# Gathered-expert side path: two expert rows per tile, dot products and scaling split between VectorE and ScalarE, final-norm rows loaded per block

A Trainium2 kernel in Tile, reviewed for correctness before it was run.

## The reference

~~~python
import math
import jax, jax.numpy as jnp
from jax import lax
import numpy as np
D_MODEL = 1024
BATCH = 1
SEQ = 1024
DEPTH = 1
MIX_WIDTH = D_MODEL
GM_WIDTH = MIX_WIDTH // 2
GM_HEADS = 4
GM_HEAD_DIM = GM_WIDTH // GM_HEADS
CHUNK = 128
SSM_WIDTH = MIX_WIDTH - GM_WIDTH
SSM_GROUP = 16
SSM_GROUPS = SSM_WIDTH // SSM_GROUP
SSM_STATE = 64
IN_WIDTH = 2 * GM_WIDTH + SSM_WIDTH
PEER_HEADS = 8
PEER_NKEYS = 128
PEER_EXPERTS = PEER_NKEYS * PEER_NKEYS
PEER_TOPK = 16
PEER_DKEY = 128
PEER_BLOCK = 128
N_MOD = 6
EPS = 1e-6
kernel_name = "hybrid_gmlp_s5_peer_adaln_block"
def _rmsnorm(x, g):
    xf = x.astype(jnp.float32)
    y = xf * lax.rsqrt(jnp.mean(xf * xf, axis=-1, keepdims=True) + EPS)
    return (y * g.astype(jnp.float32)).astype(x.dtype)
def _layernorm(x, g, b):
    xf = x.astype(jnp.float32)
    mu = jnp.mean(xf, axis=-1, keepdims=True)
    var = jnp.mean(jnp.square(xf - mu), axis=-1, keepdims=True)
    y = (xf - mu) * lax.rsqrt(var + EPS)
    return (y * g.astype(jnp.float32) + b.astype(jnp.float32)).astype(x.dtype)
def _sgu(zu, zv, ln_g, ln_b, w_s, b_s):
    u = jax.nn.gelu(zu)
    v = _layernorm(jax.nn.gelu(zv), ln_g, ln_b)
    bsz, seq, _ = v.shape
    vc = v.reshape(bsz, seq // CHUNK, CHUNK, GM_HEADS, GM_HEAD_DIM)
    mask = jnp.tril(jnp.ones((CHUNK, CHUNK), dtype=w_s.dtype))
    mixed = jnp.einsum('hij,bnjhd->bnihd', w_s * mask, vc)
    mixed = mixed + jnp.transpose(b_s)[:, :, None]
    return u * mixed.reshape(bsz, seq, GM_WIDTH)
def _ssm_combine(e1, e2):
    a1, b1 = e1
    a2, b2 = e2
    return a1 * a2, a2 * b1 + b2
def _s5(u, a_re, a_im, log_dt, b_re, b_im, c_re, c_im, d_skip, w_glu, b_glu):
    f32 = jnp.float32
    bsz, seq, _ = u.shape
    lam = lax.complex(jnp.minimum(a_re.astype(f32), -1e-4), a_im.astype(f32))
    delta = jnp.exp(log_dt.astype(f32))[:, None]
    a_bar = jnp.exp(lam * delta)
    b_mat = lax.complex(b_re.astype(f32), b_im.astype(f32))
    b_bar = ((a_bar - 1.0) / lam)[:, :, None] * b_mat
    c_mat = lax.complex(c_re.astype(f32), c_im.astype(f32))
    ug = u.astype(f32).reshape(bsz, seq, SSM_GROUPS, SSM_GROUP)
    def one_sequence(us):
        bu = jnp.einsum('gph,sgh->sgp', b_bar, us.astype(jnp.complex64))
        a = jnp.broadcast_to(a_bar, bu.shape)
        _, states = lax.associative_scan(_ssm_combine, (a, bu), axis=0)
        return jnp.einsum('ghp,sgp->sgh', c_mat, states).real
    y = lax.map(one_sequence, ug) + d_skip.astype(f32) * ug
    y = jax.nn.gelu(y.reshape(bsz, seq, SSM_WIDTH))
    y = y * jax.nn.sigmoid(y @ w_glu.astype(f32) + b_glu.astype(f32))
    return y.astype(u.dtype)
def _peer(h, w_q, keys, u_tab, v_tab):
    f32 = jnp.float32
    bsz, seq, dm = h.shape
    hb = h.reshape(-1, PEER_BLOCK, dm)
    def block(t):
        tb = t.shape[0]
        q = (t @ w_q).reshape(tb, PEER_HEADS, 2, PEER_DKEY // 2)
        s = jnp.einsum('thcd,hckd->thck', q.astype(f32), keys.astype(f32))
        top_s, top_i = lax.top_k(s, PEER_TOPK)
        cand_s = (top_s[:, :, 0, :, None] + top_s[:, :, 1, None, :]).reshape(tb, PEER_HEADS, -1)
        cand_i = (top_i[:, :, 0, :, None] * PEER_NKEYS + top_i[:, :, 1, None, :]).reshape(tb, PEER_HEADS, -1)
        best_s, pos = lax.top_k(cand_s, PEER_TOPK)
        idx = jnp.take_along_axis(cand_i, pos, axis=-1)
        g = jax.nn.softmax(best_s, axis=-1)
        act = jax.nn.gelu(jnp.einsum('thkd,td->thk', u_tab[idx], t).astype(f32))
        w = (g * act).astype(t.dtype)
        return jnp.einsum('thk,thkd->td', w, v_tab[idx])
    return lax.map(block, hb).reshape(bsz, seq, dm)
def setup_inputs(seed: int = 0) -> dict:
    key = jax.random.key(seed)
    ks = jax.random.split(key, 32)
    f32 = jnp.float32
    def nrm(k, shape, scale):
        return jax.random.normal(k, shape, f32) * scale
    L = DEPTH
    n_idx = jnp.arange(SSM_STATE, dtype=f32)
    a_im = jnp.broadcast_to(math.pi * n_idx, (L, SSM_GROUPS, SSM_STATE)) + nrm(ks[11], (L, SSM_GROUPS, SSM_STATE), 0.01)
    a_re = -0.5 + nrm(ks[10], (L, SSM_GROUPS, SSM_STATE), 0.01)
    log_dt = jax.random.uniform(ks[12], (L, SSM_GROUPS), f32, math.log(1e-3), math.log(1e-1))
    return {
        "x": nrm(ks[0], (BATCH, SEQ, D_MODEL), 1.0),
        "c": nrm(ks[1], (BATCH, D_MODEL), 1.0),
        "w_ada": nrm(ks[2], (L, D_MODEL, N_MOD * D_MODEL), 0.5 * D_MODEL ** -0.5),
        "b_ada": nrm(ks[3], (L, N_MOD * D_MODEL), 0.02),
        "g_mix": 1.0 + nrm(ks[4], (L, D_MODEL), 0.02),
        "w_in": nrm(ks[5], (L, D_MODEL, IN_WIDTH), D_MODEL ** -0.5),
        "sgu_ln_g": 1.0 + nrm(ks[6], (L, GM_WIDTH), 0.02),
        "sgu_ln_b": nrm(ks[7], (L, GM_WIDTH), 0.02),
        "w_s": nrm(ks[8], (L, GM_HEADS, CHUNK, CHUNK), CHUNK ** -0.5),
        "b_s": 1.0 + nrm(ks[9], (L, GM_HEADS, CHUNK), 0.02),
        "ssm_a_re": a_re,
        "ssm_a_im": a_im,
        "ssm_log_dt": log_dt,
        "ssm_b_re": nrm(ks[13], (L, SSM_GROUPS, SSM_STATE, SSM_GROUP), (2 * SSM_GROUP) ** -0.5),
        "ssm_b_im": nrm(ks[14], (L, SSM_GROUPS, SSM_STATE, SSM_GROUP), (2 * SSM_GROUP) ** -0.5),
        "ssm_c_re": nrm(ks[15], (L, SSM_GROUPS, SSM_GROUP, SSM_STATE), 2.0 * SSM_STATE ** -0.5),
        "ssm_c_im": nrm(ks[16], (L, SSM_GROUPS, SSM_GROUP, SSM_STATE), 2.0 * SSM_STATE ** -0.5),
        "ssm_d": nrm(ks[17], (L, SSM_GROUPS, SSM_GROUP), 0.5),
        "w_glu": nrm(ks[18], (L, SSM_WIDTH, SSM_WIDTH), SSM_WIDTH ** -0.5),
        "b_glu": nrm(ks[19], (L, SSM_WIDTH), 0.02),
        "w_out": nrm(ks[20], (L, MIX_WIDTH, D_MODEL), MIX_WIDTH ** -0.5),
        "g_ffn": 1.0 + nrm(ks[21], (L, D_MODEL), 0.02),
        "w_q": nrm(ks[22], (L, D_MODEL, PEER_HEADS * PEER_DKEY), D_MODEL ** -0.5),
        "peer_keys": nrm(ks[23], (L, PEER_HEADS, 2, PEER_NKEYS, PEER_DKEY // 2), (PEER_DKEY // 2) ** -0.5),
        "peer_u": nrm(ks[24], (L, PEER_EXPERTS, D_MODEL), D_MODEL ** -0.5),
        "peer_v": nrm(ks[25], (L, PEER_EXPERTS, D_MODEL), PEER_HEADS ** -0.5),
        "g_final": 1.0 + nrm(ks[26], (D_MODEL,), 0.02),
    }
def reference(x, c, w_ada, b_ada, g_mix, w_in, sgu_ln_g, sgu_ln_b, w_s, b_s,
              ssm_a_re, ssm_a_im, ssm_log_dt, ssm_b_re, ssm_b_im, ssm_c_re, ssm_c_im,
              ssm_d, w_glu, b_glu, w_out, g_ffn, w_q, peer_keys, peer_u, peer_v, g_final):
    cond = jax.nn.silu(c)
    for l in range(DEPTH):
        mod = cond @ w_ada[l] + b_ada[l]
        sh1, sc1, gt1, sh2, sc2, gt2 = jnp.split(mod[:, None, :], N_MOD, axis=-1)
        h = _rmsnorm(x, g_mix[l]) * (1.0 + sc1) + sh1
        z = h @ w_in[l]
        zu = z[..., :GM_WIDTH]
        zv = z[..., GM_WIDTH:2 * GM_WIDTH]
        zs = z[..., 2 * GM_WIDTH:]
        y_gm = _sgu(zu, zv, sgu_ln_g[l], sgu_ln_b[l], w_s[l], b_s[l])
        y_ssm = _s5(zs, ssm_a_re[l], ssm_a_im[l], ssm_log_dt[l], ssm_b_re[l], ssm_b_im[l],
                    ssm_c_re[l], ssm_c_im[l], ssm_d[l], w_glu[l], b_glu[l])
        y = jnp.concatenate([y_gm, y_ssm], axis=-1) @ w_out[l]
        x = x + gt1 * y
        h2 = _rmsnorm(x, g_ffn[l]) * (1.0 + sc2) + sh2
        x = x + gt2 * _peer(h2, w_q[l], peer_keys[l], peer_u[l], peer_v[l])
    return _rmsnorm(x, g_final)
_drawn_inputs = setup_inputs
def setup_inputs(seed=0):
    import zlib
    import numpy as np
    out = dict(_drawn_inputs(seed))
    spreads = {}
    factors = {'b_ada': 3.217,
     'g_mix': 8.0,
     'sgu_ln_g': 38.346,
     'sgu_ln_b': 38.937,
     'b_s': 29.645,
     'ssm_a_re': 64.0,
     'ssm_a_im': 29.432,
     'ssm_log_dt': 34.48,
     'ssm_b_re': 41.472,
     'ssm_b_im': 37.296,
     'ssm_c_re': 40.896,
     'ssm_c_im': 39.328,
     'w_glu': 31.247,
     'b_glu': 200.0,
     'g_ffn': 50.872,
     'g_final': 21.41,
     'ssm_d': 3.48}
    for name, (base, spread) in spreads.items():
        noise = np.random.default_rng([zlib.crc32(name.encode()), seed]).standard_normal(out[name].shape)
        drawn = base * np.exp(spread * noise) if base else spread * noise
        out[name] = __import__('jax').numpy.asarray(drawn.astype(out[name].dtype))
    for name, factor in factors.items():
        out[name] = (out[name] * factor).astype(out[name].dtype)
    return out
~~~

## The kernel before

This version passed the check below.

Parts that the change does not touch are left out, as marked.

~~~python
from contextlib import ExitStack
import concourse.bass as bass
import concourse.tile as tile
from concourse import mybir
from concourse.masks import make_identity
from concourse._compat import with_exitstack
F32 = mybir.dt.float32
F32R = mybir.dt.float32r
F16 = mybir.dt.float16
BF16 = mybir.dt.bfloat16
I32 = mybir.dt.int32
I16 = mybir.dt.int16
U16 = mybir.dt.uint16
AF = mybir.ActivationFunctionType
ALU = mybir.AluOpType
AX = mybir.AxisListType
PSUM = bass.MemoryType.PSUM
DRAM = bass.MemoryType.DRAM
P = 128
S = 1024
D = 1024
KD = D // P
NB = S // P
HB = 4
HT = HB * P
EPS = 1e-6
NG = 32
NGG = 16
LC = 8
NCH = HT // LC
NC = S // LC
TOPK = 16
NH = 8
NS = NH * TOPK
NE = 128
QG = 4
FMAX = 3.0e38
CFG = dict(xo=[2, 3, 4, 0, 1], gt=3, ss=7, hs=2, b1=6, nw=11, raw=1, ngb=3, rows=6, lead=5, per=6, dv=[6, 9, 9, 2, 99], early=2,
           hp=600, eo=(2, 4), em={2: 'pppxx', 4: 'Xpp'}, seg=4, plan=dict(
    op0=(-238.2, 44.5), sb0=(-21, 248.8), m5=(-490.1, 3.4), r0=(234.1, 82.1), op1=(132.1, 27.3), op2=(292.7, 7.7),
    sb1=(310, 10.8), op3=(364.9, 36.8), r1=(301.9, 79), s0=(261.5, 137.5), sb2=(303.2, 61.7), zv=(372.6, 16.7),
    r2=(434.5, 89.3), s1=(746.9, 213.2), zu=(417.8, 124.5), sb3=(451.1, 27.3), r3=(536.2, 48.7),
    s2=(469.7, 305.5), gl=(553.5, 5.5), op4=(543.1, 6.2), op5=(577.6, 1.8), sb4=(663, 101), r4=(445.7, 88.9),
    s3=(833.5, 73.1), op6=(590.2, 7.7), sb5=(768.6, 1.7), op7=(897.9, 60.4), sb6=(809.8, 27.4), sb7=(892.4, 30.9),
    gt=(858.2, 122), rel=(739, 334), s4=(981.8, 131.5), r5=(916.4, 58.6), r6=(989.9, 124.6), ld=(776, 675.7),
    oa0=(-275.5, 62.3), oa1=(155.8, 9.5), oa2=(314.1, 7), oa3=(240.1, 5.1), oa4=(394.7, 40.1), oa5=(594, 15.7),
    oa6=(572.9, 5.5), oa7=(898.3, 28.1), z0=(-1650.9, 29.9), f1=(-1496.2, 24.1), z1=(-1253, 33.5),
    pa=(-1479.5, 58), pb=(-1364.9, 1.6), pc=(-1507.3, 44.1), cs=(-1171.2, 4.5), lu=(-1201.3, 17.4),
    k0=(-1496.6, 7.4), sn=(-1527.9, 6.3), m2=(-1355.9, 33), m4=(-1275.1, 28.3), pw=(-1348.9, 7.4),
    si=(-1231.9, 3.7), k1=(-1347, 1.5), av=(-1141.5, 2.5), wu=(-1185.4, 101), cst=(-1132.1, 14.6),
# ... lines 51 to 53 left out
    wq3=(-808.5, 91.5), ky=(-851.1, 72.1)))
def bcast(ap, axis, n):
    shape = list(ap.shape)
    shape.insert(axis, n)
    idx = [slice(None)] * len(ap.shape)
    idx.insert(axis, None)
    return ap[tuple(idx)].to_broadcast(shape)
def rows(ap, n=P):
    return bass.AP(tensor=ap.tensor, offset=ap.offset, ap=[[0, n]] + [list(d) for d in ap.ap])
class Arena:
    def __init__(self, pool, name):
        self.pool, self.name, self.n, self.left = pool, name, 0, 0
    def take(self, shape, dt=F32):
# ... lines 67 to 69 left out
        if n > self.left:
            self.tile = self.pool.tile([P, 2048], F32, tag="k8", name=f"{self.name}{self.n}")
# ... lines 72 to 74 left out
        self.left -= n
        ap = self.tile[:shape[0], o:o + n]
        if dt != F32:
            ap = ap.bitcast(dt)
        if len(shape) > 2:
            names = "abcd"[:len(shape) - 1]
            ap = ap.rearrange(f"p ({' '.join(names)}) -> p {' '.join(names)}",
                              **{c: d for c, d in zip(names, shape[1:])})
        return ap
@with_exitstack
def tile_hybrid_layer(ctx: ExitStack, tc: tile.TileContext, a, out, cfg=CFG):
    nc = tc.nc
    V, A, G, T = nc.vector, nc.scalar, nc.gpsimd, nc.tensor
    NGB = cfg["ngb"]
    NDB = NB - NGB
    ND = NDB * P
    NTB = ND // 32
    NN = ND // 2 if ND > 512 else ND
    NT = ND // NN
    dram = ctx.enter_context(tc.tile_pool(name="dram", bufs=1, space=DRAM))
    zs_d = dram.tile([512, LC, NC], F32, name="zs_d")
    ys_d = dram.tile([512, LC, NC], F32, name="ys_d")
    x1_d = dram.tile([S, D], F32, name="x1_d")
    h2_d = dram.tile([max(NGB, 1) * P, D], F32, name="h2_d")
    pk_d = dram.tile([max(NGB, 1) * P, D], F32, name="pk_d")
    G_d = dram.tile([NTB, P, NE, 32], F32, name="G_d")
    gt2_d = dram.tile([P, D], F32, name="gt2_d")
    T_d = dram.tile([NDB, P, KD, P], F32, name="T_d")
    sc_d = dram.tile([max(NGB, 1), P, NH, 2, P], F32, name="sc_d")
    const = ctx.enter_context(tc.tile_pool(name="const", bufs=1, side="left"))
    psA = ctx.enter_context(tc.tile_pool(name="psA", bufs=4, space=PSUM))
    psB = ctx.enter_context(tc.tile_pool(name="psB", bufs=2, space=PSUM))
    def bankA(name):
        return psA.tile([P, 512], F32, tag="a", name=name)
    def bankB(name):
        return psB.tile([P, 2, 512], F32, tag="b", name=name)
    def rsqrt(pool, y, v):
        n = y.shape[-1]
        t = pool.tile([P, n], F32, tag="rsq_t", name="rsq_t")
        vi = pool.tile([P, n], I32, tag="rsq_i", name="rsq_i")
# ... lines 115 to 120 left out
    def mean_eps(ms):
        V.tensor_scalar(ms, ms, 1.0 / D, EPS, op0=ALU.mult, op1=ALU.add)
    def sync(dst, src):
        tc.keep_in_program_order(nc.sync.dma_start(dst, src))
    def cload(name, shape):
        t = const.tile(shape, F32, name=f"c_{name}")
        sync(t, a[name])
        return t
    ident = const.tile([P, P], F32, name="ident")
    make_identity(nc, ident)
    ones = const.tile([P, P], F32, name="ones")
# ... lines 132 to 138 left out
    mod = [const.tile([P, KD], F32, name=f"mod{i}") for i in range(6)]
    G1 = const.tile([P, KD], F32, name="G1")
    G2 = const.tile([P, KD], F32, name="G2")
    A8 = const.tile([P, 2, NGG, 2], F32, name="A8")
    sS = ctx.enter_context(tc.tile_pool(name="sS", bufs=cfg["ss"], side="right"))
    sm = tc.alloc_tile_pool(name="sm", bufs=2, side="right")
    sA = tc.alloc_tile_pool(name="sA", bufs=13 - cfg["ss"], side="right")
    sB = tc.alloc_tile_pool(name="sB", bufs=7, side="right")
    def slotS(shape, name, dt=F32):
        return sS.tile(shape, dt, tag="k8", name=name)
    def slotA(shape, name, dt=F32):
        return sA.tile(shape, dt, tag="k8", name=name)
    def slotB(shape, name, dt=F32):
        return sB.tile(shape, dt, tag="k8", name=name)
    def wload(src, c0, name, eng=None, slot=slotA):
        w = [slot([P, 4, 512], f"{name}_{i}") for i in range(2)]
        for i in range(2):
            (eng or nc.sync.dma_start)(w[i], src[i * 512:(i + 1) * 512, c0:c0 + 512].rearrange("(k p) n -> p k n", p=P))
        return lambda k: w[k // 4][:, k % 4]
    def run(gen):
        for _ in gen:
            pass
    def mod_split(i):
        mc = [sB.tile([P, 512], F32, tag="v", name=f"mc{i}_{c}", bufs=2) for c in range(2)]
        k = 0
        for w, n in mod_load(i, "pppp"):
            for kk in range(n):
                for c in range(2):
                    src = w[:, kk, c * 512:(c + 1) * 512]
                    if k:
                        V.scalar_tensor_tensor(mc[c], src, cs[:, k:k + 1], mc[c], op0=ALU.mult, op1=ALU.add)
                    else:
                        V.tensor_scalar(mc[c], src, cs[:, k:k + 1], None, op0=ALU.mult)
                k += 1
            yield
# ... lines 174 to 177 left out
        V.tensor_add(mod[i], pm[:, :KD], bada[:, i * KD:(i + 1) * KD])
    early = {}
    def mod_sums(i):
        mp = bankB(f"mp{i}").rearrange("p a b -> p (a b)")
        k = 0
        for w, n in early[i]:
            for kk in range(n):
                if k:
# ... lines 186 to 190 left out
        mc = sm.tile([P, D], F32, tag="x", name=f"mc{i}", bufs=3)
        A.copy(mc, mp)
        mod_late(i, mc)
    def mod_load(i, src):
        ws, k = [], 0
        for c in src:
            n = {"X": 4, "p": 2, "x": 1}[c]
            v = a["w_ada"][k * P:(k + n) * P, i * D:(i + 1) * D].rearrange("(k p) n -> p k n", p=P)
            if c == "X":
                w = sB.tile([P, 4, D], F32, tag="X", name=f"wada{i}_{k}", bufs=1)
            elif c == "x":
                w = sm.tile([P, 1, D], F32, tag="x", name=f"wada{i}_{k}", bufs=3)
# ... lines 203 to 206 left out
            else:
                nc.gpsimd.dma_start(w, v)
            ws.append((w, n))
            k += n
        return ws
    def mod_late(i, mc):
        pm = bankA(f"pm{i}")
# ... lines 214 to 216 left out
    def sumsq(x, ms, key):
        sq = sm.tile([P, D], BF16, tag="sq", name=f"sq{key}", bufs=1)
        A.activation(sq, x, AF.Square, accum_out=ms)
    hT = []
    xin = {}
# ... lines 222 to 227 left out
    def front(hf):
        h = [slotS([P, 4, HT], f"hT{hf}_{i}") for i in range(2)]
        hT.append(h)
        ms = sm.tile([P, HB], F32, tag="ms", name=f"msi{hf}")
        xs = []
        for j2 in range(2):
            x = xin[hf, j2]
            for j in range(2):
                sumsq(x[:, j], ms[:, j2 * 2 + j:j2 * 2 + j + 1], f"i{hf}_{j2}_{j}")
                xs.append(x[:, j])
        mean_eps(ms)
        r = sm.tile([P, HB], F32, tag="r", name=f"ri{hf}")
# ... lines 240 to 251 left out
    def wzs(k):
        return wz[k // 4][:, k % 4]
    def mod_pair(i, j):
        mc = sm.tile([P, D], F32, tag="x", name=f"mc{i}", bufs=3)
        row = sm.tile([1, D], F32, tag="x", name=f"row{j}", bufs=3)
        pr, pm = bankB(f"pr{j}"), bankB(f"pm{i}{j}")
        W = {}
# ... lines 259 to 265 left out
        for c in range(2):
            cs = slice(c * 512, (c + 1) * 512)
            for k in range(KD):
# ... lines 269 to 272 left out
                else:
                    V.tensor_scalar(mc[:, cs], W[c, 0, i][:, 0], cc, None, op0=ALU.mult)
            A.copy(row[:, cs], pr[:1, c])
            for n, (x, p) in enumerate(((mc, P), (row, 1))):
                for m in range(c * 4, c * 4 + 4):
                    T.matmul(pm[:, c, n * 4 + m % 4:n * 4 + m % 4 + 1], x[:, m * P:(m + 1) * P], ones[:p, 0:1],
                             start=(n == 0 and m % 4 == 0), stop=True, skip_group_check=True)
            ms = slice(c * 4, c * 4 + 4)
            for n, i_ in enumerate((i, j)):
                V.tensor_add(mod[i_][:, ms], pm[:, c, n * 4:n * 4 + 4], bada[:, i_ * KD + c * 4:i_ * KD + c * 4 + 4])
            V.scalar_tensor_tensor(G1[:, ms], mod[1][:, ms], 1.0, gmix[:, ms], op0=ALU.add, op1=ALU.mult)
    S5 = {}
    def s5_alloc():
        S5["CN"] = [slotB([P, NGG, LC, 16], f"CN{i}") for i in range(2)]
        S5["SIN"] = [slotB([P, NGG, P], f"SIN{i}") for i in range(2)]
        S5["TOE"] = []
        return S5["CN"], S5["SIN"], S5["TOE"]
    prep = s5_prep(tc, a, Arena(sA, "pr"), slotA, slotA, slotB, bankA, s5_alloc, A8, ident, cT)
    next(prep)
# ... lines 292 to 295 left out
    for i in cfg["eo"]:
        early[i] = mod_load(i, cfg["em"][i])
    def modulate(hf):
        for k in range(KD):
            hk = hT[hf][k // 4][:, k % 4]
            if k % 2:
                A.activation(hk, hk, AF.Identity, bias=mod[0][:, k:k + 1], scale=G1[:, k:k + 1])
            else:
                V.tensor_scalar(hk, hk, G1[:, k:k + 1], mod[0][:, k:k + 1], op0=ALU.mult, op1=ALU.add)
    def z_s(hf, ns, split=False):
# ... lines 306 to 311 left out
        for n in ns:
# ... lines 313 to 315 left out
            zs = sB.tile([P, LC, NCH], F32, tag="v", name=f"zs{hf}_{n}", bufs=2)
# ... lines 317 to 320 left out
    def load_U():
        for i in range(2):
            u = (slotS if i else slotB)([P, NG // 2, NC], f"U{i}")
            U.append(u)
            for t in range(LC):
                (nc.sync if t % 2 else nc.scalar).dma_start(
# ... lines 327 to 334 left out
    def prep_end():
        nonlocal cs
        cs = sm.tile([P, KD], F32, name="cs", bufs=1)
# ... lines 338 to 344 left out
    def s5_in():
        nonlocal X
        X = sB.tile([P, NGG, 2, NC], F32, tag="X", name="X", bufs=1)
# ... lines 348 to 362 left out
    SEG = cfg["seg"]
    SL = NC // SEG
    AS = const.tile([P, 2, NGG, 2], F32, name="AS")
    def powers():
# ... lines 367 to 370 left out
        tmp = sm.tile([P, NGG, SL], F32, tag="x", name="pwt", bufs=3)
# ... lines 372 to 387 left out
    def madd(name, am, x0, x1, h):
        t1 = sm.tile([P, NGG, 2, SEG], F32, tag="t1", name=f"t1_{name}", bufs=1)[:, :, :, :h]
        t2 = sm.tile([P, NGG, 2, SEG], F32, tag="t2", name=f"t2_{name}", bufs=1)[:, :, :, :h]
# ... lines 391 to 395 left out
    def scan():
        nonlocal cs, eps
        XH = X.rearrange("p g r (h c) -> p g r h c", h=SEG)
# ... lines 399 to 404 left out
        for r in range(2):
            for q in range(2):
                hs = D // (NGG * n)
                for h0 in range(1, SEG, hs):
                    h1 = min(h0 + hs, SEG)
                    k = h1 - h0
                    t = sm.tile([P, D], F32, tag="x", name=f"fx{r}{q}_{h0}", bufs=3)[:, :NGG * k * n].rearrange("p (g h c) -> p g h c", g=NGG, h=k)
# ... lines 412 to 414 left out
        cs = sm.tile([P, NGG, 2, SEG], F32, tag="t2", name="cs2", bufs=1).rearrange("p g r h -> p (g r h)")[:, :KD]
        V.tensor_copy(cs, cT)
        eps = sm.tile([P, NGG, 2, SEG], F32, tag="t1", name="eps", bufs=1)
        V.memset(eps, EPS)
        yield
    def z_v(hf, y, wz):
        vs.append(y)
        mvs.append(sm.tile([P, HB, 2], F32, tag="mv", name=f"mv{hf}"))
        for j in range(HB):
# ... lines 424 to 427 left out
            st = sm.tile([P, 6], F32, tag="st", name=f"st{hf}_{j}")
# ... lines 429 to 431 left out
    def v_norm(hf):
        y, mv = vs[hf], mvs[hf]
        ve = sm.tile([P, HB], F32, tag="ve", name=f"ve{hf}")
        V.tensor_scalar(ve, mv[:, :, 1], eps[:, 0, 0, 0:1], None, op0=ALU.add)
        r = sm.tile([P, HB], F32, tag="r", name=f"rv{hf}")
# ... lines 437 to 445 left out
    def load_cst():
# ... lines 447 to 449 left out
        nc.scalar.dma_start(cst[:, 1], rows(a["sgu_ln_b"]))
        nc.scalar.dma_start(cst[:, 2], rows(a["b_s"]))
        nc.scalar.dma_start(cst[:, 3], a["w_s"].rearrange("p h n -> p (h n)"))
        wsT = cst[:, 3].rearrange("p (h n) -> p h n", h=4)
# ... lines 454 to 456 left out
    def z_u(hf, wz):
        y = slotA([P, 4, HT], f"gm{hf}")
        gm.append(y)
        for n in range(4):
            pz = bankA(f"pzu{hf}_{n}")
# ... lines 462 to 465 left out
    def mix(hf):
        for j in range(HB):
# ... lines 468 to 470 left out
            mx = sm.tile([P, 4, P], F32, tag="x", name=f"mx{hf}_{j}", bufs=3)
# ... lines 472 to 476 left out
    def row_bcast(dst, col, name):
        pb = bankB(f"pb_{name}")
        for k in range(KD):
            dg = sm.tile([P, P], F32, tag="diag", name=f"diag_{name}{k}", bufs=2)
            V.tensor_scalar(dg, ident, col[:, k:k + 1], None, op0=ALU.mult)
            T.matmul(pb[:, k // 4, (k % 4) * P:(k % 4 + 1) * P], ones, dg, start=True, stop=True)
        A.copy(dst, pb.rearrange("p a b -> p (a b)"))
        return dst
    ss = []
    def s5_out():
        Yg = [slotA([P, NG // 2, NC], f"Yg{i}") for i in range(2)]
# ... lines 488 to 510 left out
    def load_wq(i):
        w = slotA([P, 2, D], f"wq{i}")
        nc.sync.dma_start(w, a["w_q"][i * 256:(i + 1) * 256, :].rearrange("(k p) n -> p k n", p=P))
        wq.append(w)
    wo = [None] * 4
    def load_wo(i, slot):
        wo[i] = slot([P, 2, D], f"wo{i}")
        nc.sync.dma_start(wo[i], a["w_out"][i * 256:(i + 1) * 256, :].rearrange("(k p) n -> p k n", p=P))
    def gate1():
        nonlocal gt1
        gt1 = row_bcast(sm.tile([P, D], F32, name="bc1", bufs=1), mod[2], "gt1")
        yield
    def glu(hf, slot):
# ... lines 524 to 526 left out
        for k in range(4):
            (nc.sync if k % 2 else nc.scalar).dma_start(ysT[:, k], ys_d[k * P:(k + 1) * P, :, hf * NCH:(hf + 1) * NCH])
        s = slotS([P, 4, HT], f"ss{hf}")
        ss.append(s)
        for n in range(4):
            pg = bankA(f"pg{hf}_{n}")
# ... lines 533 to 535 left out
            sg = sm.tile([P, LC, NCH], F32, tag="x", name=f"sg{hf}_{n}", bufs=3)
# ... lines 537 to 539 left out
    keys = sm.tile([P, NH, P], F32, name="keys", bufs=1)
    ms2 = sm.tile([P, NB], F32, name="ms2", bufs=1)
    r2 = sm.tile([P, NB], F32, name="r2", bufs=1)
    xns, direct = {}, (0, 1, 6, 7)
    def outproj(b):
        hf, j = b // HB, b % HB
        x1 = sm.tile([P, D], F32, tag="x", name=f"x1_{b}", bufs=3)
        nc.scalar.dma_start(x1, a["x"][b * P:(b + 1) * P, :])
        pb = bankB(f"po{b}")
        for i, (k, n) in enumerate((k, n) for k in range(KD) for n in range(2)):
            src = gm[hf] if k < 4 else ss[hf]
            T.matmul(pb[:, n], src[:, k % 4, j * P:(j + 1) * P], wo[k // 2][:, k % 2, n * 512:(n + 1) * 512],
                     start=(k == 0), stop=(k == KD - 1))
            if i == 7:
                yield
        with tc.high_priority(offset=cfg["hp"]):
            pv = pb.rearrange("p a b -> p (a b)")
            V.tensor_mul(pv, pv, gt1)
            V.tensor_add(x1, x1, pv)
            sumsq(x1, ms2[:, b:b + 1], f"f{b}")
            nc.sync.dma_start(x1_d[b * P:(b + 1) * P, :], x1)
            mean_eps(ms2[:, b:b + 1])
            rsqrt(sm, r2[:, b:b + 1], ms2[:, b:b + 1])
            if b in direct:
                xns[b] = sm.tile([P, D], F32, tag="x", name=f"xn{b}", bufs=3)
                V.tensor_scalar(xns[b], x1, r2[:, b:b + 1], None, op0=ALU.mult)
        yield
    def late_gt2():
        bc2 = sm.tile([P, D], F32, tag="x", name="bc2", bufs=3)
        nc.scalar.dma_start(gt2_d, row_bcast(bc2, mod[5], "gt2"))
    gx = kp = sC = tk = iot = iot8 = None
    def slotC(shape, name, dt=F32):
        return sC.tile(shape, dt, tag="k8", name=name)
    def mid():
        nonlocal gx, kp, sC, tk, iot, iot8
        sB.release()
        gx = ctx.enter_context(tc.tile_pool(name="gx", bufs=1, side="left"))
        kp = tc.alloc_tile_pool(name="tk", bufs=1, side="left")
        sC = tc.alloc_tile_pool(name="sC", bufs=4, side="right")
        tk = topk_consts(tc, kp)
        iot = kp.tile([P, P], F32, name="iot")
        G.iota(iot, pattern=[[1, P]], base=0, channel_multiplier=0, allow_small_or_imprecise_dtypes=True)
        iot8 = kp.tile([P, P, 8], F16, name="iot8")
# ... lines 583 to 585 left out
    def scatter(b, I32t, J16, gT):
        t0 = b * P
        for q in range(4):
            GS = [slotS([P, NE // 2, 32], f"GS{b}_{q}_{i}") for i in range(2)]
            for t8 in range(4):
                s1 = q * 32 + t8 * 8
                hot = kp.tile([P, P, 8], F16, tag="hs", name=f"hot{b}_{s1}", bufs=cfg["hs"])
                V.tensor_tensor(hot, iot8, bcast(J16[:, s1:s1 + 8], 1, P), op=ALU.is_equal)
                pg = bankB(f"pgs{b}_{s1}")
                for o in range(8):
                    if o % 4 == 0:
                        a1 = kp.tile([P, 4, P], F32, tag="a1", name=f"a1_{b}_{s1 + o}", bufs=2)
                        V.tensor_tensor(a1, bcast(iot, 1, 4), bcast(I32t[:, s1 + o:s1 + o + 4], 2, P), op=ALU.is_equal)
                    if o % 2 == 0:
                        b1 = kp.tile([P, 2, P], F32, tag="b1", name=f"b1_{b}_{s1 + o}", bufs=cfg["b1"])
                        if (s1 + o) // 2 % cfg["dv"][b] == 0:
                            V.tensor_tensor(b1, hot[:, :, o:o + 2].rearrange("p j t -> p t j"),
                                            bcast(gT[:, s1 + o:s1 + o + 2], 2, P), op=ALU.mult)
                        else:
                            for n in range(2):
                                A.activation(b1[:, n], hot[:, :, o + n], AF.Copy,
                                             scale=gT[:, s1 + o + n:s1 + o + n + 1])
                    T.matmul(pg[:, o // 4, (o % 4) * P:(o % 4 + 1) * P], b1[:, o % 2], a1[:, o % 4], start=True, stop=True)
                pgv = pg.rearrange("p a (t i) -> p i (a t)", t=4)
                for i in range(2):
# ... lines 611 to 615 left out
    def score(b):
        if not tqs:
            tqs.append(slotA([P, 2, KD, P], "tq"))
        tq = tqs[0]
        T32, qT = tq[:, 0], tq[:, 1]
        xn = xns.get(b)
        if xn is None:
            xn = sm.tile([P, D], F32, tag="x", name=f"xn{b}", bufs=3)
# ... lines 624 to 626 left out
        for k2 in range(2):
# ... lines 628 to 631 left out
            for k in range(4):
                kk = k2 * 4 + k
                A.activation(T32[:, kk], pt[:, k * P:(k + 1) * P], AF.Identity,
                             bias=mod[3][:, kk:kk + 1], scale=G2[:, kk:kk + 1])
        for h4 in range(2):
            pq = bankA(f"pq{b}_{h4}")
# ... lines 638 to 645 left out
        for h4 in range(2):
# ... lines 647 to 652 left out
            A.copy(sc[:, h4 * 4:h4 * 4 + 4].rearrange("p h c n -> p c h n"),
                   ps.rearrange("p c (h n) -> p c h n", h=4))
        if b < NDB:
            scs[b] = sc
            nc.sync.dma_start(T_d[b], T32)
        else:
            nc.sync.dma_start(sc_d[b - NDB], sc)
            for i in range(2):
                pt = bankA(f"ph{b}_{i}")
                for k in range(4):
                    T.transpose(pt[:, k * P:(k + 1) * P], T32[:, i * 4 + k], ident)
                A.copy(xn[:, i * 512:(i + 1) * 512], pt)
            nc.sync.dma_start(h2_d[(b - NDB) * P:(b - NDB + 1) * P, :], xn)
    def route(b):
        if b < NDB:
            sc = scs.pop(b)
            get = lambda h: sc[:, h]
        else:
            part = {}
            def get(h):
                if h % 2 == 0:
                    part[0] = kp.tile([P, 2, 2, P], F32, tag="hs", name=f"scr{b}_{h}", bufs=cfg["hs"])
                    nc.sync.dma_start(part[0], sc_d[b - NDB, :, h:h + 2])
                return part[0][:, h % 2]
        i32, j16, g = yield from topk(tc, kp, tk, get, b)
        if b >= NDB:
            gi = gx.tile([P, NS], F32, name=f"gw{b}")
            ix = gx.tile([P, NS], I32, name=f"ix{b}")
            V.tensor_copy(gi, g)
            fi = kp.tile([P, NS], F32, tag="fi", name=f"fi{b}")
            V.scalar_tensor_tensor(fi, i32, 128.0, j16, op0=ALU.mult, op1=ALU.add)
            V.tensor_copy(ix, fi)
            tops[b] = ix, gi
        else:
            ij = kp.tile([P, 2, NS], F32, tag="ij", name=f"ij{b}")
# ... lines 688 to 693 left out
            It = kp.tile([P, P], F32, tag="It", name=f"It{b}", bufs=2)
            Jt = kp.tile([P, P], F16, tag="Jt", name=f"Jt{b}", bufs=2)
            gT = kp.tile([P, P], F32, tag="gT", name=f"gT{b}", bufs=2)
# ... lines 697 to 703 left out
    NR, NSC, NPU = 28, 3, 16
# ... lines 705 to 715 left out
    def release():
# ... lines 717 to 720 left out
        tp = ctx.enter_context(tc.tile_pool(name="tp", bufs=1, side="right"))
        Th = tp.tile([P, KD, ND], F32R, name="Th")
        Tl = tp.tile([P, KD, ND], F32R, name="Tl")
        up = ctx.enter_context(tc.tile_pool(name="up", bufs=cfg["raw"], side="right"))
        wp = ctx.enter_context(tc.tile_pool(name="wp", bufs=cfg["nw"], side="right"))
        dp = ctx.enter_context(tc.tile_pool(name="dp", bufs=2, side="right"))
        acc = dp.tile([P, NDB - 2, D], F32, name="acc", bufs=1)
        for b in range(NDB):
            ts = slice(b * P, (b + 1) * P)
            t32 = up.tile([P, KD, P], F32, tag=("ur", "vr")[b % 2], name=f"t32_{b}")
# ... lines 731 to 735 left out
    def finish(b, x1, parts, pool, gt2, gf):
        ms = pool.tile([P, 3], F32, tag="ms", name=f"msf{b}", bufs=6)
        sq = pool.tile([P, D], BF16, tag="junk", name=f"sqf{b}", bufs=1)
        for n, (sl, y) in enumerate(parts):
            V.tensor_mul(y, y, gt2[:, sl])
            V.tensor_add(x1[:, sl], x1[:, sl], y)
            A.activation(sq[:, sl], x1[:, sl], AF.Square, accum_out=ms[:, n:n + 1])
        if len(parts) > 1:
            V.tensor_add(ms[:, 0:1], ms[:, 0:1], ms[:, 1:2])
        mean_eps(ms[:, 0:1])
        r = pool.tile([P, 1], F32, tag="r", name=f"rf{b}", bufs=6)
        rsqrt(pool, r, ms[:, 0:1])
        for sl, _ in parts:
            V.scalar_tensor_tensor(x1[:, sl], x1[:, sl], r, gf[:, sl], op0=ALU.mult, op1=ALU.mult)
            nc.sync.dma_start(out[b * P:(b + 1) * P, sl], x1[:, sl])
    HALF = [slice(n * 512, (n + 1) * 512) for n in range(2)]
    fin = []
    def load_x1(b, x1):
        tc.keep_in_program_order(nc.gpsimd.dma_start(x1, x1_d[b * P:(b + 1) * P, :]))
        return x1
    def final_rows(pool):
        for n, src in enumerate((gt2_d, rows(a["g_final"]))):
            fin.append(pool.tile([P, D], F32, name=f"fin{n}", bufs=1))
            nc.scalar.dma_start(fin[n], src)
    def side_work():
        for b in range(NDB + cfg["early"], NB):
            yield from route(b)
        kp.release()
        rp = rq[0] = ctx.enter_context(tc.tile_pool(name="rp", bufs=cfg["rows"], side="left"))
        final_rows(rp)
        for n in range(NGB):
            ix, gw = tops[NDB + n]
            hn = rp.tile([P, D], F32, tag="hn", name=f"hn{n}", bufs=1)
            nc.scalar.dma_start(hn, h2_d[n * P:(n + 1) * P, :])
            act = rp.tile([P, NS], F32, tag="act", name=f"act{n}", bufs=1)
            for s in range(NS):
                row = rp.tile([P, D], F32, tag="row", name=f"ru{n}_{s}")
                G.indirect_dma_start(out=row, out_offset=None, in_=a["peer_u"],
                                     in_offset=bass.IndirectOffsetOnAxis(ap=ix[:, s:s + 1], axis=0))
                junk = rp.tile([P, D], BF16, tag="junk", name=f"jk{n}_{s}", bufs=1)
                V.tensor_tensor_reduce(out=junk, in0=row, in1=hn, scale=1.0, scalar=0.0, op0=ALU.mult,
                                       op1=ALU.add, accum_out=act[:, s:s + 1])
                yield
            A.activation(act, act, AF.Gelu_apprx_tanh)
            V.tensor_mul(act, act, gw)
            ac = rp.tile([P, D], F32, tag="hn", name=f"gacc{n}", bufs=1)
            for s in range(NS):
                row = rp.tile([P, D], F32, tag="row", name=f"rv{n}_{s}")
                G.indirect_dma_start(out=row, out_offset=None, in_=a["peer_v"],
                                     in_offset=bass.IndirectOffsetOnAxis(ap=ix[:, s:s + 1], axis=0))
                if s == 0:
                    V.tensor_scalar(ac, row, act[:, 0:1], None, op0=ALU.mult)
                else:
                    V.scalar_tensor_tensor(ac, row, act[:, s:s + 1], ac, op0=ALU.mult, op1=ALU.add)
                yield
            x1 = load_x1(NDB + n, rp.tile([P, D], F32, tag="row", name=f"xf{n}"))
            finish(NDB + n, x1, [(slice(0, D), ac)], rp, *fin)
    side = side_work()
    def pull(n):
        for _ in range(n):
            if next(side, 0) == 0:
                return
    Gt, Ut, Wt, Vt, Wf, res = {}, {}, {}, {}, {}, []
    def load_u(i):
        ur = up.tile([P, KD, P], F32, tag="ur", name=f"ur{i}")
        nc.sync.dma_start(ur, a["peer_ut"][i])
        u = slotS([P, 2, KD, P], f"u{i}", F32R)
        A.copy(u[:, 0], ur)
        V.tensor_tensor(u[:, 1], ur, u[:, 0].bitcast(F32), op=ALU.subtract)
        Ut[i] = u[:, 0], u[:, 1]
    def load_v(i):
        vr = up.tile([P, D], F32, tag="vr", name=f"vr{i}")
        nc.sync.dma_start(vr, a["peer_v"][i * P:(i + 1) * P, :])
        v = slotS([P, 2, D], f"v{i}", F32R)
        A.copy(v[:, 0], vr)
        V.tensor_tensor(v[:, 1], vr, v[:, 0].bitcast(F32), op=ALU.subtract)
        Vt[i] = (v[:, 0], v[:, 1])
    def stage1(i):
# ... lines 814 to 816 left out
        w = wp.tile([P, ND], F32, tag="w", name=f"w{i}")
        for n in range(NT):
            pa = bankA(f"pa{i}_{n}")
            ns = slice(n * NN, (n + 1) * NN)
            for k in range(KD):
                for m, (l, r) in enumerate(((uh, Th), (uh, Tl), (ul, Th))):
                    T.matmul(pa[:, :NN], l[:, k, :], r[:, k, ns],
                             start=(k == 0 and m == 0), stop=(k == KD - 1 and m == 2))
# ... lines 825 to 827 left out
    def load_g(g):
        Gt[g] = []
        for n in range(NT):
            nb = NN // 32
            t = dp.tile([P, nb, QG * 32], F32, tag="Gt", name=f"Gt{g}_{n}", bufs=cfg["gt"])
            nc.scalar.dma_start(t, G_d[n * nb:(n + 1) * nb, :, g * QG:(g + 1) * QG, :].rearrange("b j i t -> j b (i t)"))
            Gt[g].append(t)
    def weigh(i):
        w = Wf.pop(i)
# ... lines 837 to 840 left out
        wh = wp.tile([P, ND], F32R, tag="w", name=f"wh{i}")
        wl = wp.tile([P, ND], F32R, tag="w", name=f"wl{i}")
# ... lines 843 to 845 left out
    NGR = NE // QG
    def stage2(g):
        def terms(q):
            (wh, wl), (vh, vl) = Wt[g * QG + q], Vt[g * QG + q]
            return enumerate(((wh, vh), (wh, vl), (wl, vh)))
        def res_unit(tb, n):
            ts = slice(tb * P, (tb + 1) * P)
# ... lines 853 to 857 left out
        def acc_unit(tb, n):
            ts = slice(tb * P, (tb + 1) * P)
            po = bankA(f"pd{g}_{tb}_{n}")
            for q in range(QG):
                for m, (l, r) in terms(q):
                    T.matmul(po, l[:, ts], r[:, n * 512:(n + 1) * 512],
                             start=(q == 0 and m == 0), stop=(q == QG - 1 and m == 2))
            ap = acc[:, tb - 2, n * 512:(n + 1) * 512]
            if g == NGR - 1:
                return po
            if g == 0:
                A.copy(ap, po)
            else:
                V.tensor_add(ap, ap, po)
        if g == 0:
            res.extend(bankB(f"res{tb}") for tb in range(2))
        accs = [(tb, n) for tb in range(2, NDB) for n in range(2)]
        ress = [(tb, n) for tb in range(2) for n in range(2)]
        if g < NGR - 1:
            for u, t in enumerate(accs):
                acc_unit(*t)
                if u < len(ress):
                    res_unit(*ress[u])
        else:
            xs = [slotS([P, 2, D], f"x1_{i}") for i in range(3)]
            xs = [xs[tb // 2][:, tb % 2] for tb in range(NDB)]
            for tb in cfg["xo"]:
                load_x1(tb, xs[tb])
            for tb in range(2, NDB):
                ap = acc[:, tb - 2, :]
                V.tensor_mul(ap, ap, fin[0])
                V.tensor_add(xs[tb], xs[tb], ap)
            for t in ress:
                res_unit(*t)
            for tb in range(2):
                finish(tb, xs[tb], [(HALF[n], res[tb][:, n]) for n in range(2)], rq[0], *fin)
            for tb in range(2, NDB):
                finish(tb, xs[tb], [(HALF[n], acc_unit(tb, n)) for n in range(2)], rq[0], *fin)
    L = cfg["lead"]
    def lead(i0, i1):
        for i in range(i0, i1):
            yield from stage1(i)
    def mod5():
        mc = sm.tile([P, D], F32, tag="x", name="mc5", bufs=3)
# ... lines 902 to 918 left out
    def prep_steps(n):
        for _ in range(n):
            next(prep, None)
            yield
    items = dict(
        z0=(zs0, 5, ""), f1=(fr1, 4, ""), z1=(lambda: z_s(1, range(4)), 4, "z0 f1"),
        pa=(lambda: prep_steps(1), 1, ""), pb=(lambda: prep_steps(4), 4, "pa"), pc=(lambda: prep_steps(4), 4, "pb"),
# ... lines 926 to 934 left out
        zv=(half1_v, 4, "mid vn z1"), zu=(half1_u, 6, "zv op1 op2 op3"), gl=(lambda: glu(1, slotS), 4, "ag"),
        gt=(gt2_row, 1, "m5"), rel=(release, NDB, "gt op7 sb7"), ld=(lambda: lead(0, L), 2 * L, "rel"))
    for i in range(4):
        items[f"wq{i}"] = lambda i=i: one(load_wq, i), 1, f"wq{i - 1}" if i else "z0"
        items[f"wo{i}"] = lambda i=i: one(load_wo, i, slotC if i // 2 else slotS), 1, "mid" if i // 2 else "z0"
    for b in range(NB):
# ... lines 941 to 944 left out
        items[f"r{b}"] = lambda b=b: route(b), NR, f"sb{b}"
        if b < NDB:
            items[f"s{b}"] = lambda b=b: put(b), NPU, f"r{b}"
    ends, busy = {}, -1e6
# ... lines 949 to 968 left out
    for i in range(NE):
# ... lines 970 to 978 left out
        if i % QG:
            load_v(i)
        pull(cfg["per"])
        if i % QG == 0:
            if i >= max(L, 1):
# ... lines 984 to 987 left out
def s5_prep(tc, a, ar, slot, slotk, slotb, bankA, alloc, A8, ident, cT):
    nc = tc.nc
    V, A, G, T = nc.vector, nc.scalar, nc.gpsimd, nc.tensor
    W = NGG
    ts, tt, stt = V.tensor_scalar, V.tensor_tensor, V.scalar_tensor_tensor
    def small(shape=(P, W), dt=F32):
        return ar.take(shape, dt)
    def load(name, shape):
        t = small(shape)
        nc.scalar.dma_start(t, a[name])
        return t
    Br = load("ssm_b_re", (P, W, 16))
    Bi = load("ssm_b_im", (P, W, 16))
# ... lines 1001 to 1005 left out
    dsk = small((16, NG, 16))
    nc.scalar.dma_start(dsk, rows(a["ssm_d"], 16))
    yield
    CN, SIN, TOE = alloc()
# ... lines 1010 to 1013 left out
    def horner(x, cs):
        r = small()
        ts(r, x, cs[0], cs[1], op0=ALU.mult, op1=ALU.add)
        for c in cs[2:]:
            tt(r, r, x, op=ALU.mult)
            ts(r, r, c, None, op0=ALU.add)
        return r
    def exp_parts(x):
        k = small()
# ... lines 1023 to 1035 left out
        for kk, pp in ((k1, p1), (k2, p2)):
# ... lines 1037 to 1039 left out
            V.tensor_copy(pp, ki.bitcast(F32))
        return em, p1, p2
    ts(ldt, ldt, 88.5, -170.0, op0=ALU.min, op1=ALU.max)
    em, p1, p2 = exp_parts(ldt)
# ... lines 1044 to 1049 left out
    X = small()
# ... lines 1051 to 1053 left out
    E = small()
# ... lines 1055 to 1062 left out
    Y = small()
# ... lines 1064 to 1090 left out
    PW = [small((P, LC + 1, W)) for _ in range(2)]
# ... lines 1092 to 1127 left out
    BB = [small((P, W, 16)) for _ in range(2)]
# ... lines 1129 to 1137 left out
    SB = [slot([P, W, LC, 16], f"SB{i}") for i in range(2)]
# ... lines 1139 to 1149 left out
    def toe(gq):
        K = slotk([16, NG // 2, LC, 16], f"K{gq}")
# ... lines 1152 to 1175 left out
def topk_consts(tc, pool):
# ... lines 1177 to 1181 left out
    st = pool.tile([P, TOPK, NS], I16, name="tk_st")
    sx = pool.tile([P, TOPK, NS], I16, name="tk_sx")
    sv = pool.tile([P, TOPK], F32, name="tk_sv")
# ... lines 1185 to 1189 left out
def topk(tc, pool, tk, get, b):
    nc = tc.nc
    V, A, G = nc.vector, nc.scalar, nc.gpsimd
    NCD = tk["starts"][TOPK]
    m = pool.tile([P, NH, 2, TOPK], F32, tag="m", name=f"m{b}")
    ix = pool.tile([P, NH, 2, TOPK], U16, tag="ix", name=f"ixs{b}")
# ... lines 1196 to 1206 left out
    ca = pool.tile([P, NH, NCD], F32, tag="ca", name=f"ca{b}")
# ... lines 1208 to 1212 left out
    bs = pool.tile([P, TOPK, NH], F32, tag="bs", name=f"bs{b}")
    po = pool.tile([P, TOPK, NH], U16, tag="po", name=f"po{b}")
# ... lines 1215 to 1219 left out
    g = pool.tile([P, TOPK, NH], F32, tag="g", name=f"g{b}", bufs=2)
    V.tensor_tensor(g, bs, bs[:, 0:1, :].to_broadcast([P, TOPK, NH]), op=ALU.subtract)
    A.activation(g, g, AF.Exp)
    s = pool.tile([P, NH], F32, tag="sm", name=f"sm{b}")
# ... lines 1224 to 1227 left out
    code = pool.tile([P, 2, TOPK, NH], I16, tag="code", name=f"code{b}")
# ... lines 1229 to 1231 left out
    dd = pool.tile([P, 2, TOPK, NH], I16, tag="dd", name=f"dd{b}")
# ... lines 1233 to 1235 left out
    mk = pool.tile([P, TOPK, NS], I16, tag="mk", name=f"mk{b}", bufs=1)
# ... lines 1237 to 1248 left out
    ci = pool.tile([P, NS], I32, tag="ci", name=f"ci{b}")
    yield from lookup(0, pos, tk["st"], ci)
    i32 = pool.tile([P, NS], I32, tag="i32", name=f"i32{b}", bufs=2)
    V.tensor_scalar(i32, ci, 6, None, op0=ALU.logical_shift_right)
    V.tensor_scalar(ci, ci, 63, None, op0=ALU.bitwise_and)
    bp = pool.tile([P, NS], I16, tag="bp", name=f"bp{b}")
    V.tensor_tensor(bp, pos, ci, op=ALU.subtract)
    j16 = pool.tile([P, NS], I16, tag="j16", name=f"j16{b}", bufs=2)
    yield from lookup(1, bp, tk["sx"], j16)
    return i32, j16, g.rearrange("p k h -> p (k h)")
_ORDER = ['x', 'c', 'w_ada', 'b_ada', 'g_mix', 'w_in', 'sgu_ln_g', 'sgu_ln_b', 'w_s', 'b_s', 'ssm_a_re', 'ssm_a_im',
# ... lines 1260 to 1284 left out
def kernel(**inputs):
# ... lines 1286 to 1291 left out
    for name, v in _layout(inputs).items():
        arrays[f"in_{name}_dram"] = v
        aps[name] = nc.dram_tensor(f"in_{name}_dram", v.shape, _mybir.dt.from_np(v.dtype), kind="ExternalInput").ap()
    out = nc.dram_tensor("out_0_dram", (S, D), F32, kind="ExternalOutput").ap()
# ... lines 1296 to 1300 left out
~~~

## The change

The token blocks served by gathering expert rows now fetch two rows into one `[P, GP, D]` tile. VectorE then does one wide multiply or add per pair, while ScalarE does the row sums through `accum_out` and the per-token scaling through `scale=`. This relieves VectorE of the fused reduce and the scalar-tensor-tensor chain. To pay for the wider tiles, the two final-norm rows no longer have tiles of their own: each block reloads them into a `row` slot, and the last block's copy serves the closing stage.

~~~diff
--- before.py
+++ after.py
@@ -33,10 +33,11 @@
 NH = 8
 NS = NH * TOPK
 NE = 128
 QG = 4
+GP = 2
 FMAX = 3.0e38
-CFG = dict(xo=[2, 3, 4, 0, 1], gt=3, ss=7, hs=2, b1=6, nw=11, raw=1, ngb=3, rows=6, lead=5, per=6, dv=[6, 9, 9, 2, 99], early=2,
+CFG = dict(xo=[2, 3, 4, 0, 1], gt=3, ss=7, hs=2, b1=6, nw=11, raw=1, ngb=3, rows=4, lead=5, per=6, dv=[6, 9, 9, 2, 99], early=2,
            hp=600, eo=(2, 4), em={2: 'pppxx', 4: 'Xpp'}, seg=4, plan=dict(
     op0=(-238.2, 44.5), sb0=(-21, 248.8), m5=(-490.1, 3.4), r0=(234.1, 82.1), op1=(132.1, 27.3), op2=(292.7, 7.7),
     sb1=(310, 10.8), op3=(364.9, 36.8), r1=(301.9, 79), s0=(261.5, 137.5), sb2=(303.2, 61.7), zv=(372.6, 16.7),
     r2=(434.5, 89.3), s1=(746.9, 213.2), zu=(417.8, 124.5), sb3=(451.1, 27.3), r3=(536.2, 48.7),
@@ -752,44 +753,50 @@
     fin = []
     def load_x1(b, x1):
         tc.keep_in_program_order(nc.gpsimd.dma_start(x1, x1_d[b * P:(b + 1) * P, :]))
         return x1
-    def final_rows(pool):
-        for n, src in enumerate((gt2_d, rows(a["g_final"]))):
-            fin.append(pool.tile([P, D], F32, name=f"fin{n}", bufs=1))
-            nc.scalar.dma_start(fin[n], src)
+    def final_rows(pool, n):
+        f = pool.tile([P, GP, D], F32, tag="row", name=f"fin{n}")
+        for e, src in enumerate((gt2_d, rows(a["g_final"]))):
+            nc.scalar.dma_start(f[:, e], src)
+        fin[:] = [f[:, 0], f[:, 1]]
     def side_work():
         for b in range(NDB + cfg["early"], NB):
             yield from route(b)
         kp.release()
         rp = rq[0] = ctx.enter_context(tc.tile_pool(name="rp", bufs=cfg["rows"], side="left"))
-        final_rows(rp)
         for n in range(NGB):
             ix, gw = tops[NDB + n]
-            hn = rp.tile([P, D], F32, tag="hn", name=f"hn{n}", bufs=1)
+            hn = rp.tile([P, GP, D], F32, tag="hn", name=f"hn{n}", bufs=1)[:, 0]
             nc.scalar.dma_start(hn, h2_d[n * P:(n + 1) * P, :])
             act = rp.tile([P, NS], F32, tag="act", name=f"act{n}", bufs=1)
-            for s in range(NS):
-                row = rp.tile([P, D], F32, tag="row", name=f"ru{n}_{s}")
-                G.indirect_dma_start(out=row, out_offset=None, in_=a["peer_u"],
-                                     in_offset=bass.IndirectOffsetOnAxis(ap=ix[:, s:s + 1], axis=0))
-                junk = rp.tile([P, D], BF16, tag="junk", name=f"jk{n}_{s}", bufs=1)
-                V.tensor_tensor_reduce(out=junk, in0=row, in1=hn, scale=1.0, scalar=0.0, op0=ALU.mult,
-                                       op1=ALU.add, accum_out=act[:, s:s + 1])
-                yield
+            junk = rp.tile([P, D], BF16, tag="junk", name=f"jk{n}", bufs=1)
+            def fetch(src, s0, name):
+                row = rp.tile([P, GP, D], F32, tag="row", name=f"{name}{n}_{s0}")
+                for e in range(GP):
+                    G.indirect_dma_start(out=row[:, e], out_offset=None, in_=a[src],
+                                         in_offset=bass.IndirectOffsetOnAxis(ap=ix[:, s0 + e:s0 + e + 1], axis=0))
+                return row
+            for s in range(0, NS, GP):
+                row = fetch("peer_u", s, "ru")
+                V.tensor_mul(row, row, bcast(hn, 1, GP))
+                for e in range(GP):
+                    A.activation(junk, row[:, e], AF.Copy, accum_out=act[:, s + e:s + e + 1])
+                    yield
             A.activation(act, act, AF.Gelu_apprx_tanh)
             V.tensor_mul(act, act, gw)
-            ac = rp.tile([P, D], F32, tag="hn", name=f"gacc{n}", bufs=1)
-            for s in range(NS):
-                row = rp.tile([P, D], F32, tag="row", name=f"rv{n}_{s}")
-                G.indirect_dma_start(out=row, out_offset=None, in_=a["peer_v"],
-                                     in_offset=bass.IndirectOffsetOnAxis(ap=ix[:, s:s + 1], axis=0))
-                if s == 0:
-                    V.tensor_scalar(ac, row, act[:, 0:1], None, op0=ALU.mult)
-                else:
-                    V.scalar_tensor_tensor(ac, row, act[:, s:s + 1], ac, op0=ALU.mult, op1=ALU.add)
-                yield
-            x1 = load_x1(NDB + n, rp.tile([P, D], F32, tag="row", name=f"xf{n}"))
+            ac2 = rp.tile([P, GP, D], F32, tag="hn", name=f"gacc{n}", bufs=1)
+            for s in range(0, NS, GP):
+                row = fetch("peer_v", s, "rv")
+                for e in range(GP):
+                    A.activation(row[:, e] if s else ac2[:, e], row[:, e], AF.Copy, scale=act[:, s + e:s + e + 1])
+                    yield
+                if s:
+                    V.tensor_add(ac2, ac2, row)
+            ac = ac2[:, 0]
+            V.tensor_add(ac, ac, ac2[:, 1])
+            final_rows(rp, n)
+            x1 = load_x1(NDB + n, rp.tile([P, GP, D], F32, tag="row", name=f"xf{n}")[:, 0])
             finish(NDB + n, x1, [(slice(0, D), ac)], rp, *fin)
     side = side_work()
     def pull(n):
         for _ in range(n):
~~~

## The check

The check is the build for the chip, then a run in the instruction-level simulator with its race detector on. The run must end, and the outputs must be finite and agree with the reference within bounds. The ways it can end:

A. it passes
B. a data race: two accesses to the same memory (SBUF, PSUM or DRAM) that nothing orders, a PSUM bank conflict among them
C. a semaphore race: a wait that different increments can meet, or an increment or clear that is not ordered with a wait and can change what the wait sees
D. deadlock or hang: instructions wait on each other for ever, whether the build finds the cycle, the simulator stops, or the run times out
E. NaN or inf turns up in an output or on the way
F. wrong values: finite, but they differ from the reference by more than the check allows
G. a read of memory that was never written or still holds another tile's data, or an access out of bounds
H. the build refuses the kernel: no space, an operand or instruction that the hardware rules do not allow, or a check of the builder such as low-precision accumulation
I. the chip stops the program with an error

## The review, before the run

**Space (riskiest).** A `row` slot grows from 4096 to 8192 bytes per partition, `hn` also doubles, and the two separate `fin` tiles disappear.
- The `rp` pool is now 4×8192 + 8192 + 512 (`act`) + 2048 (`junk`) + about 640 (`ms`, `r`, and the two rsqrt tags). That is about 44160 bytes, against about 40190 before.
- Beside it on the right: `sS` 57344, `Th`/`Tl` 40960, `ur`/`vr` 8192, `wp` 11×2560 = 28160, and `acc` plus `Gt` 12288 + 15360. The sum is 162304.
- On the left: `gx` 3072 and `const` about 2.1 KiB, including an estimate for the hidden `cload` lines.
- The total is about 211680. The Trainium skill's SBUF page leaves 224 − 16 = 208 KiB, or 212992 bytes.
- The unchanged phase with `sS`, `sA`, `sB` and `sm` all open adds up to about 211580 by the same count, and it builds. The new phase should fit, with little over 1 KiB spare.

**Lifetime of `fin`.** It is now a rotating `row` tile.
- Within block n, the order of first writes is the `rv` tiles, then `fin{n}`, `xf{n}`, and the next block's `ru` tiles. Four slots cover `fin` and `xf` held together, with two left for prefetch.
- `finish` needs only those two tiles and `ac`, so nothing waits on a later row.
- After n = 2 no further `row` tile is made, so the final `stage2` reads of `fin[0]` and `*fin` see a live tile.
- Yields per block are unchanged: 128 for `peer_u` and 128 for `peer_v`, because each `e` yields. Three blocks give 768 plus those of `route`, against 128×6 = 768 pulls. A drain must therefore follow in the hidden lines.
- If the last `stage2` were emitted before that drain, it would name `fin1`. That tile would simply hold its slot until read, and the rows would run on three. This forms no cycle.

**Rows in flight.** Both indirect DMAs write disjoint halves `row[:, e]`. `V.tensor_mul(row, row, bcast(hn, 1, GP))` touches the whole tile, so it waits for both. The ScalarE sums follow that multiply. In the second phase ScalarE scales in place and `V.tensor_add(ac2, ac2, row)` follows both halves. The slot is released only after its last reader.

**`hn` tag, one slot.** `gacc{n}` reuses `hn{n}`. Its first write needs `act`, which already depends on every product with `hn`. The next `hn` waits for `finish` to stop reading `ac`. Its ScalarE-queue DMA waits on VectorE work that needs only earlier ScalarE instructions.

**`junk`, one slot.** All writes come from ScalarE, in order. `finish` shares the tag and takes it after the dot products are done.

**Initialisation.** At `s == 0` both halves of `ac2` are written directly, and `if s:` skips the add. Afterwards `ac2[:, 0]` holds the even slots and `ac2[:, 1]` the odd ones, and one add joins them. The spare half of `hn` and of `xf` is never read. All 128 columns of `act` are written before the Gelu.

**Shapes and names.** `bcast(hn, 1, GP)` gives `[P, 2, D]`. `fin` now holds access patterns, and `gt2[:, sl]` slices them as before. Tile names carry `n` and `s0`, so they stay unique.

**Operand rules.** `AF.Copy` with a per-partition `scale` already appears in `scatter`. A BF16 output with an fp32 `accum_out` already appears in `sumsq`. `Copy` with `accum_out` is the only new combination. Nothing here touches PSUM.

**Numerics.** The Trainium skill's activation-table page says the accumulator adds fp32 results, so the BF16 `junk` does not round the dot product. The split accumulator changes only the order of additions. Indices `ix[:, s0 + e]` pair with `act[:, s + e]` in both phases.

**Least trust:** the space sum, then the moved load of `fin`.

Chances: A 0.87, B 0.01, C 0.01, D 0.03, E 0.005, F 0.02, G 0.015, H 0.035, I 0.005.

Forecast: A

## The result

The version passed the check. It also gave the right result on a Trainium2 chip.

## Why

The run settles that the kernel builds, ends and gives right values in the simulator and on a chip. The reasons below come from reading the code. None of the slips was run.

**Space.** Each `row` slot is now `[P, GP, D]`, 8192 bytes per partition instead of 4096. The change pays for this with `rows=4` in place of 6 and by dropping two 4096-byte `fin` tiles. By the review's sum the late phase takes about 211680 bytes of about 208 KiB, with part of `const` estimated. One more slot, `rows=5`, adds 8192 bytes and by the same sum would pass the limit, so the build should refuse it. The exact allocation is not printed; the successful build shows only that it fits.

**The rotating `fin` tile.** `final_rows(rp, n)` takes a `row` slot after the last `peer_v` tile of its block and before `xf{n}`. The two tiles hold two of the four slots while `finish` runs, and `finish` waits for no later row. Tile keeps a slot until every access traced on that tile is done, so later rows cannot overwrite `fin` while `finish` or the last `stage2` still has to read it.

The line `fin[:] = [f[:, 0], f[:, 1]]` replaces the list. With the old `append`, the second block would pass four entries through `*fin` to `finish`, which has room for two, and the call would fail while the kernel is being built.

**Rows of a pair.** Two indirect DMAs write `row[:, 0]` and `row[:, 1]`. In the first phase `V.tensor_mul(row, row, bcast(hn, 1, GP))` reads and writes both halves, so it follows both DMAs, and each `A.activation(junk, row[:, e], AF.Copy, accum_out=...)` follows it. In the second phase ScalarE scales each half in place and `V.tensor_add(ac2, ac2, row)` follows both. Tile sees every one of these accesses and sets the waits.

**First pair of the accumulator.** At `s == 0` the scaled rows go straight to `ac2[:, e]`, so both halves are written before any add reads them. The guard `if s:` matters: without it, the add at `s == 0` would bring in the first pair unscaled, since `row` was only read there. That would be finite and wrong.

**The single `hn` slot.** `gacc{n}` takes the slot of `hn{n}`. Its first write needs `act` after the Gelu, and `act` needs all 128 sums, hence every product with `hn`. No later line reads `hn{n}`. Had one done so that also needed a value from `gacc{n}`, the slot could not have been freed for the first write of `gacc{n}`, and the build would have found a deadlock.

**Sums and numbers.** The products stay in an fp32 `row`, and only the unused `junk` is BF16. `accum_out` writes one fp32 column of `act` for each slot. The first phase sums on ScalarE instead of in the fused VectorE reduce, and the second keeps even and odd slots in separate halves until `V.tensor_add(ac, ac, ac2[:, 1])`. Both change rounding only. `Copy` with `accum_out` was the one combination that the review found new, and the simulator and the chip both accepted it.

**Not settled.** The visible `pull` in the main loop makes 768 pulls, while the side work yields 768 times plus those of one `route`. Further pulls or a drain must stand in lines left out, because the last block's rows did reach `out`. Whether they stand before or after the last `stage2` is not shown; both orders hold by the slot argument. The error margin and any gain in time are not shown either.

## On a chip

The chip also gave the right result, so correctness there is not left open for the run made; speed is. The Trainium skill's SBUF page says a VectorE instruction with two SBUF inputs contends with GpSimd instructions that read SBUF, but infers that descriptor generation needs the write interface, which a `tensor_tensor` does not take from GpSimd; whether the wide multiplies and adds hinder the gathers here is not shown.

## The review in hindsight

The forecast was right. Two steps decided it. The first was counting both sides of SBUF for the late phase and comparing the sum with an unchanged phase of nearly the same size that already built. The second was following `fin` as a rotating tile: "`finish` needs only those two tiles and `ac`, so nothing waits on a later row." The review also tried the case in which the last `stage2` is emitted before the drain, which the visible lines could not rule out.

One sentence is too narrow. It says the next `hn` load "waits on VectorE work that needs only earlier ScalarE instructions". That VectorE work in `finish` also needs `xf{n}`, which `load_x1` brings in through the GpSimd queue with `nc.gpsimd.dma_start`. The load stands earlier in code order and needs a `row` slot, the rows of `x1_d` that `outproj` wrote and its kept place in program order, none of which waits on that `hn` load, so the conclusion is unchanged.

## What to carry to other kernels

When a tile in a rotating tag is widened, add up every pool open in the same phase on both sides of SBUF against the usable limit; here one more slot would not have fitted by the count. When a long-lived tile moves into a rotating tag, list the tiles first written after it and check that its last reader waits for none that need the slots it holds. When an accumulator starts from a direct write instead of a clear, check that every part is written on the first trip and that the first add is skipped.
